# A change to a kernel

A Trainium2 kernel in raw Bass. Each change is traced through the code before it is run; then its result is given, and at the end why.

## The inputs

From the reference program:

~~~python
D_MODEL = 1024
BATCH = 1
SEQ = 512
DEPTH = 1
CHUNK = 64
N_META = 16
PAD = CHUNK - N_META
A_KDIM = 128
A_HEADS = D_MODEL // A_KDIM
A_FDIM = A_HEADS * A_KDIM
A_WIDTH = D_MODEL // 2
A_VDIM = A_WIDTH // A_HEADS
POOL_WINDOWS = (2, 4, 8, 16)
B_GROUPS = 4
B_WIDTH = D_MODEL // 2
B_GDIM = B_WIDTH // B_GROUPS
N_BRANCH = 2
SPLITS = (A_FDIM, 2 * A_FDIM, 2 * A_FDIM + A_WIDTH, 2 * A_FDIM + 2 * A_WIDTH,
          2 * A_FDIM + 2 * A_WIDTH + B_WIDTH, 2 * A_FDIM + 2 * A_WIDTH + B_WIDTH + D_MODEL)
IN_COLS = 2 * A_FDIM + 2 * A_WIDTH + B_WIDTH + N_BRANCH * D_MODEL
D_FF = ((8 * D_MODEL // 3 + 127) // 128) * 128
CONV_W = 3
EPS = 1e-6
DEPTH_2 = 2
HEAD_DIM = 64
N_Q_HEADS = 12
N_KV_HEADS_A = 4
N_MEM_HEADS = 4
N_MEM = 256
MIX_WIDTH = (N_Q_HEADS + N_MEM_HEADS) * HEAD_DIM
W_IN_A = (N_Q_HEADS + 2 * N_KV_HEADS_A + N_MEM_HEADS) * HEAD_DIM
W_IN_B = (3 * N_Q_HEADS + N_MEM_HEADS) * HEAD_DIM
WINDOW = 128
BLOCK = 128
GRID_W = 64
NA_ROWS_MAX = 8
NA_COLS = 16
def setup_inputs(seed=0):
    out = dict(first_inputs(seed))
    for name, value in second_inputs(seed + 1).items():
        if name != "x":
            out[name + "_2"] = value
    return out
def setup_inputs(seed=0):
    import zlib
    import numpy as np
    out = dict(_drawn_inputs(seed))
    spreads = {}
    factors = {'b_f': 8.0,
     'head_norm_g': 2.733,
     'conv_b': 8.0,
     'norm_mix_2': 6.479,
     'norm_ffn_2': 2.726,
     'norm_mem_2': 8.0,
     'norm_final_2': 2.875,
     'sink_a_2': 4.831}
    for name, (base, spread) in spreads.items():
        noise = np.random.default_rng([zlib.crc32(name.encode()), seed]).standard_normal(out[name].shape)
        drawn = base * np.exp(spread * noise) if base else spread * noise
        out[name] = __import__('jax').numpy.asarray(drawn.astype(out[name].dtype))
    for name, factor in factors.items():
        out[name] = (out[name] * factor).astype(out[name].dtype)
    return out
~~~

## The kernel

This version passes the check below. Parts that the changes do not touch are left out, as marked.

~~~python
from contextlib import ExitStack
import concourse.bass as bass
from concourse import mybir
from concourse.alu_op_type import AluOpType as ALU
ACT = mybir.ActivationFunctionType
AX = mybir.AxisListType
F32 = mybir.dt.float32
F32R = mybir.dt.float32r
U8 = mybir.dt.uint8
P = 128
D = 1024
KD = D // P
SEQ = 512
META = 16
T1 = META + SEQ
# ... lines 16 to 18 left out
VD = 64
# ... lines 20 to 27 left out
HD = 64
QH = 12
KVA = 4
MH = 4
AH = QH + MH
NMEM = 256
GRID_R, GRID_C = 8, 64
BC = GRID_C // 4
NEG = -1e30
SLOT = FH * P
UNIT = KD * P
def columns():
    at, n = {}, 0
    for name, width in (("lb0", 8), ("lb1", 8), ("norm1", 8), ("b_f", 8), ("head_g", 4), ("pool_scale", 4),
                        ("norm2", 8), ("conv_w", 3 * FT), ("conv_b", FT), ("final_g", 8), ("mix_g", 16),
                        ("ffn_g", 16), ("mem_g", 8), ("out_g", 8), ("sink", QH)):
        at[name] = n
        n += width
    at["all"] = n
# ... lines 47 to 54 stand in the diff
    return at
def build(nc, t):
    pc, cc = columns(), constant_columns()
    ctx = ExitStack()
    with ctx:
        def sem(name):
            return ctx.enter_context(nc.semaphore(name))
        fixed = [(nc.sbuf_usable_end - nc.sbuf_bytes_remaining + 31) // 32 * 32]
        def sb(at, name, shape, dt=F32):
            size = 1 if dt == U8 else 4
            for n in shape[1:]:
                size *= n
            x = nc.alloc_sbuf_tensor_at(name, shape, dt, offset=at[0])
# ... lines 68 to 75 stand in the diff
        tiny = sb(fixed, "tiny", [P, 1])
        minus = sb(fixed, "minus", [P, 4])
        tails = [fixed[0] + 4 * SLOT * i + 4 * UNIT for i in (0, 1, 4, 5)]
        raw = [sb(fixed, f"raw{i}", [P, SLOT]) for i in range(2)]
        w_at = [fixed[0] + 4 * SLOT * i for i in range(2)]
        w_hi = [sb(fixed, f"w_hi{i}", [P, SLOT], F32R) for i in range(2)]
        w_lo = [sb(fixed, f"w_lo{i}", [P, SLOT], F32R) for i in range(2)]
        H = sb(fixed, "H", [P, KD, T1])
        z_hi = sb(fixed, "z_hi", [P, KD, T1], F32R)
        z_lo = sb(fixed, "z_lo", [P, KD, T1], F32R)
        region = fixed[0]
        at = [region]
# ... lines 88 to 95 left out
        at = [first_rows]
# ... lines 97 to 102 left out
        at = [scratch]
# ... lines 104 to 111 left out
        at = [scratch + 5 * 4 * T1]
# ... lines 113 to 115 left out
        at = [region + 2 * HEADS * 4 * T1]
        mix_hi = sb(at, "mix_hi", [P, KD, T1], F32R)
        mix_lo = sb(at, "mix_lo", [P, KD, T1], F32R)
        at = [region]
# ... lines 120 to 123 left out
        si = sb(at, "si", [P, T1])
        gv = sb(at, "gv", [P, T1])
        ffn_end = at[0]
# ... lines 127 to 132 stand in the diff
        memory_end = at[0]
# ... lines 134 to 141 stand in the diff
        neg_max = [sb(at, f"neg_max{i}", [P, 4]) for i in range(3)]
        row_sum = [sb(at, f"row_sum{i}", [P, 4]) for i in range(3)]
        sink_exp = [sb(at, f"sink_exp{i}", [P, 4]) for i in range(3)]
# ... lines 145 to 152 stand in the diff
        v_tok = sb(at, "v_tok", [P, 4, QH * HD])
        assert at[0] <= scratch
        scaled_heads = [sb([scratch + i * 4 * 2 * T1], f"scaled_heads{i}", [P, 2, SEQ]) for i in range(2)]
        att_scale = sig
        first_bias = sb([scratch], "bias0", [P, GRID_R * (48 + 32 + 32)])
        ls_first = sb([scratch + 2 * 4 * T1], "ls0", [P, 4, 3 * P])
        assert 4 * 4 * 3 * P <= 3 * 4 * T1
        ls_second = [sb([tails[b]], f"ls1_{b}", [P, 3 * P]) for b in range(4)]
        rpb_raw = [sb([w_at[i] + 4 * UNIT], f"rpb_raw{i}", [P, GRID_R, 48]) for i in range(2)] + [rpb_last]
        assert at[0] <= scratch
# ... lines 163 to 170 stand in the diff
        pin_hi, pin_lo = ([sb([region + slot * 4 * T1], f"pin_{kind}{g}", [P, T1], F32R) for g, slot in enumerate(slots)]
                          for kind, slots in (("hi", (1, 3, 6, 11)), ("lo", (2, 5, 7, 15))))
        at = [scratch]
# ... lines 174 to 178 left out
        X = [sb(at, f"X{i}", [P, T1]) for i in range(3)]
# ... lines 180 to 195 left out
        ident = con[:, cc["ident"]:cc["ident"] + P]
        ones = con[:, cc["ones"]:cc["ones"] + P]
        pair_ones = con[:, cc["pair_ones"]:cc["pair_ones"] + P]
        restart = con[:, cc["restart"]:cc["restart"] + T1]
        eps = con[:, cc["eps"]:cc["eps"] + 1]
# ... lines 201 to 217 left out
        used = sem("used")
# ... lines 219 to 237 left out
            def at(self, name, count):
                return self.sems[name], count + self.base[name]
        def rounds(prefix, *counts, start={}):
            sems = stage(prefix, *counts[0])
            base, out = {n: start.get(n, 0) for n in sems}, []
            for c in counts:
                out.append(Round(sems, dict(base)))
                for n in sems:
                    base[n] += c[n]
            return out
# ... lines 248 to 252 left out
        n2, norm_a0, norm_f0, norm_a1, norm_f1 = rounds("late", late_counts, twice, late_counts,
# ... lines 254 to 257 left out
        f1, *ffn2 = rounds("ffn", ffn_counts, {**ffn_counts, "conv": 0}, {**ffn_counts, "conv": 0})
        masks_ready = sem("masks_ready")
# ... lines 260 to 270 stand in the diff
        STREAM = [("qf", 16, UNIT), ("v", 4, UNIT), ("pinog", 8, UNIT), ("gates", 16, UNIT), ("branch", 8, UNIT),
                  ("out", 8, UNIT)]
# ... lines 273 to 277 left out
        for l in range(2):
            STREAM += [(f"qk{l}", (10, 14)[l], UNIT), (f"v{l}", (2, 8)[l], (UNIT, 2 * 384)[l]),
# ... lines 280 to 282 left out
        UNITS, WIDTHS = {}, []
        for name, count, width in STREAM:
# ... lines 285 to 305 left out
        def banks(i):
            return (ps[1][:, 1, :], ps[2][:, 0, :], ps[2][:, 1, :])[i % 3]
# ... lines 308 to 312 left out
        def first_scale(column, rows=P):
# ... lines 314 to 316 left out
        def ls(r, b):
            return (ls_first[:, b, :], ls_second[b][:, :], ls_third[:, b, :])[r]
        def memory_bank(m, c=0):
            i, b = (2, m % 4) if m % 4 < 2 else ((3, 1)[m // 4], c)
            return ps[i][:, b, 0:NMEM]
# ... lines 322 to 333 left out
        def last_bank(m, half=0):
# ... lines 335 to 342 left out
        def key_block(memory, b, j):
            return j if memory else max(b - 1, 0) + j
        def head_steps(eng, step, first=0):
# ... lines 346 to 375 left out
        def _(sp):
# ... lines 377 to 443 left out
            def bias_load(h, r):
                sp.wait_ge(*atts[1].at("bias", h - 2))
                for rq in range(GRID_R):
                    rows = slice(GRID_R - 1 - rq, 2 * GRID_R - 1 - rq)
# ... lines 448 to 450 left out
            for l in range(2):
# ... lines 452 to 455 left out
                for i in range(qkw // (2 * P)):
                    if l == 1 and 2 <= i < 5:
                        sp.wait_ge(used, n + 2)
# ... lines 459 to 483 left out
        def _(pool):
# ... lines 485 to 488 left out
            for name, count in ATT_START.items():
                pool.nop().then_inc(atts[0][name], count)
# ... lines 491 to 523 left out
            def head(h):
# ... lines 525 to 531 left out
            def low(src, hi, lo, done):
                pool.tensor_tensor(lo, src, hi.bitcast(F32), ALU.subtract).then_inc(done, 1)
# ... lines 534 to 545 left out
                        low(gv[:, 0:tokens], g_hi[:, j, 0:tokens], g_lo[:, j, 0:tokens], s["lo"])
                    with pool.Fori(0, FH) as j:
                        body(j)
# ... lines 549 to 559 stand in the diff
                            pool.wait_ge(*s.at("ls", 4 * h - 8))
                        pool.tensor_tensor(bias[l][r][:, 0:3 * P], att_con[:, 0:3 * P],
                                           con[:, bass.ds(cc["slopes"] + h, 1)].to_broadcast([P, 3 * P]),
                                           ALU.mult).then_inc(s["bias"], 1)
                    else:
                        pool.wait_ge(rpb_loaded[r], 128 * g + 128)
                        pool.wait_ge(*s.at("ls", 4 * h - 8))
                        at_ = 0
                        for v, (first, n) in enumerate(((1, 2), (0, 3), (0, 2))):
# ... lines 569 to 576 left out
                        x.then_inc(s["bias"], 1)
                biases(0, 0, 0)
                biases(1, 0, 1)
                pool.wait_ge(used, UNITS[f"out{l}"] + 2)
# ... lines 581 to 583 left out
            pool.wait_ge(last["rows"], KD - 1)
# ... lines 585 to 590 left out
        def _(act):
            def split_hi(n, s, width=UNIT):
                act.wait_ge(w_loaded[s], (n - s) * 8 + 16)
                act.wait_ge(used, n + 1)
                act.activation(w_hi[s][:, 0:width], raw[s][:, 0:width], ACT.Copy).then_inc(hi_done, 1)
# ... lines 596 to 622 left out
            act.activation(z_hi[:, :, 0:META], z_meta[:, :, :], ACT.Copy).then_inc(n1["hi"], 1)
# ... lines 624 to 638 left out
            def late_scale(s, tokens, into=row_scale):
                act.wait_ge(*s.at("wide", 1))
                act.activation(shaped(tokens, into), psv(tokens, 3), ACT.Copy).then_inc(s["copied"], 1)
            n = UNITS["qf"]
            def qf_step(h):
                split_hi(n + 2 * h + 2, 0)
                act.wait_ge(used, n + 2 * h + 3)
                act.activation(two(sig[:, :]), out528(0), ACT.Sigmoid).then_inc(qs["sig"], 1)
                split_hi(n + 2 * h + 3, 1)
                act.wait_ge(used, n + 2 * h + 4)
# ... lines 649 to 652 left out
            def logarithms(h):
                act.wait_ge(mx["scan"], h + 1)
                act.activation(lf[:, :], qf[:, 2 * h + 1, :], ACT.Ln, scale=lbc[:, 1, h:h + 1],
                               bias=lbc[:, 0, h:h + 1]).then_inc(mx["ln"], 1)
            def log_keys(h):
                act.wait_ge(mx["sub"], LEVELS * h)
                act.wait_ge(mx["k"], h + 1)
                act.activation(B[:, :], kk[:, :], ACT.Ln, bias=tiny[:, :]).then_inc(mx["log_k"], 1)
# ... lines 661 to 704 left out
            def head(h):
# ... lines 706 to 734 left out
                act.activation(kdt[:, 1:, :], chunked(ps[2][:, 1, P:], 3), ACT.Copy).then_inc(mx["kdt"], 1)
# ... lines 736 to 738 left out
                act.wait_ge(used, n + 2 * h + 4)
                act.activation(two(gates[:, HEADS + h, :]), out528(1), ACT.Copy).then_inc(ps_free[1], 1)
                if h + 1 < HEADS:
                    split_hi(n + 2 * h + 3, 1)
            def taken(p):
                act.wait_ge(mx["o"], 2 * p + 3)
                act.activation(qf[:, 4 * p, META:], ps[3][:, 0, :], ACT.Copy).then_inc(mx["o_read"], 1)
                act.activation(qf[:, 4 * p, 0:META], ps[3][:, 1, 96:96 + META], ACT.Copy).then_inc(mx["o_read"], 1)
# ... lines 747 to 749 left out
            def inverse(p, i):
                act.wait_ge(oas["sum"], p + 1)
# ... lines 752 to 754 left out
                act.activation(qf[:, 4 * p + 2, :], qf[:, 4 * p + 2, :], ACT.Exp, scale=-0.5).then_inc(oas["inv"], 1)
# ... lines 756 to 758 left out
            for p in range(3):
                act.wait_ge(oas["z"], p + 1)
                act.activation(z_hi[:, p, :], qf[:, 4 * p, :], ACT.Copy).then_inc(oas["hi"], 1)
# ... lines 762 to 766 left out
            act.activation(z_hi[:, 3, :], qf[:, 12, :], ACT.Copy).then_inc(oas["hi"], 1)
            n = UNITS["branch"]
            for i in range(4):
                for s in range(2):
# ... lines 771 to 776 left out
                    act.activation(mix_hi[:, m, :], zt[s][:, :], ACT.Copy).then_inc(brs["hi"], 1)
            def residual_squares(name, tokens, sems, g=None, g2=None, order=None):
                n, freed = UNITS[name], FREED[name]
                def one(m, s, width):
                    if sems:
                        act.wait_ge(ps_free[s], freed[s] + 2 + m // 2)
                        hi, x, square = z_hi[:, m, 0:tokens], h_tile(tokens, m), sq[s][:, 0:tokens]
                        if order:
# ... lines 785 to 787 left out
                            act.activation(blocked(z), x, ACT.Identity, scale=g(m)).then_inc(sems["z"], 1)
                            act.wait_ge(*sems.at("z", m + 1))
                            act.activation(hi, z, ACT.Copy).then_inc(sems["z_hi"], 1)
                        elif g:
                            act.activation(hi, x, ACT.Identity, scale=g(m)).then_inc(sems["z_hi"], 1)
# ... lines 793 to 822 left out
            def merged_squares():
                n, freed, sums = UNITS["down_b"], FREED["down_b"], norm_a0
                for u, (kind, m) in enumerate(MERGED):
                    act.wait_ge(used, n + u + 3)
                    split_hi(n + u + 2, (n + u) % 2, WIDTHS[n + u + 2])
                    if kind == "down":
# ... lines 829 to 831 left out
                        act.activation(z_hi[:, m, 0:SEQ], x, ACT.Identity, scale=lbc[:, 4, m:m + 1])\
# ... lines 833 to 835 left out
                        act.activation(sq[i][:, 0:SEQ], x, ACT.Square).then_inc(sums["sq"], 1)
                        act.activation((ur, vr)[i][:, 0:SEQ], x, ACT.Square, scale=vec("final_g", m))\
# ... lines 838 to 846 stand in the diff
                    elif m == 6 and kind == "mem":
                        act.wait_ge(*sums.at("inv", 9))
                        act.activation(stat[:, 7, 0:4], stat[:, 6, 0:4], ACT.Sqrt).then_inc(sums["root"], 1)
            def last_squares():
                n, freed = UNITS["down1_b"], FREED["down1_b"]
                def rows(m):
                    act.wait_ge(last["turned"], m + 1)
                    act.activation(out_rows[:, :, m * P:(m + 1) * P],
                                   last_bank(m).rearrange("p (c f) -> p c f", c=CHUNKS), ACT.Copy)\
                       .then_inc(last["rows"], 1)
# ... lines 857 to 872 left out
                for half in range(2):
# ... lines 874 to 882 left out
                    for i in range(2):
                        c = 2 * half + i
                        act.activation(out_rows[:, c, DONE:], last_bank(KD - 1, half)[:, i * P:(i + 1) * P],
                                       ACT.Identity, scale=last_scale(c)).then_inc(last["out_act"], 1)
            def ffn(tag, tokens, s, norm, own, before=None, between=None, **scales):
                for b, half in enumerate("ab"):
# ... lines 889 to 892 left out
                    def body(j, width, first=False):
# ... lines 894 to 907 left out
                        act.activation(g_hi[:, j, 0:tokens], gv[:, 0:tokens], ACT.Copy).then_inc(s["hi"], 1)
# ... lines 909 to 919 left out
                    elif b and tag == "":
# ... lines 921 to 925 left out
            def layer(l):
                n, freed = UNITS[f"qk{l}"], FREED[f"qk{l}"]
# ... lines 928 to 941 stand in the diff
                    split_hi(n + m + 2, half, WIDTHS[n + m + 2])
                    if m == 0 and l == 1:
                        late_scale(norm_a[l], SEQ, att_scale)
                    elif m == 0:
# ... lines 946 to 964 stand in the diff
                    for c in range(2):
                        x = act.activation(v_tok[:, c, half * width:(half + 1) * width],
                                           v_bank(l, half, c)[:, 0:width], ACT.Identity, scale=token_scale(l, c))
                    x.then_inc(atts[l]["va"], 1)
                def exps(h, r, memory, blocks):
                    for b in blocks:
                        lo, width = span(memory, b)
                        act.activation(ls(r, b)[:, lo:lo + width], ls(r, b)[:, lo:lo + width], ACT.Exp,
                                       bias=neg_max[r][:, b:b + 1], accum_out=row_sum[r][:, b:b + 1])\
                           .then_inc(s["exp"], 1)
                def copy(h, memory, b):
# ... lines 976 to 978 left out
                    act.activation(pts[b % 2][:, 0:width], ps[3][:, b % 2, 0:width], ACT.Copy).then_inc(s["pa"], 1)
                def step(h, r, n_, g):
                    mid, back = 1 <= n_ <= AH, 2 <= n_ < AH + 2
                    memory = n_ - 1 >= QH
                    if back:
                        copy(h - 2, n_ - 2 >= QH, 0)
                    if mid:
                        act.wait_ge(*s.at("neg", h))
                        if l == 0 and not memory:
                            act.activation(sink_exp[(r + 2) % 3][:, :], neg_max[(r + 2) % 3][:, :], ACT.Exp,
                                           bias=vec("sink", h - 1))
# ... lines 990 to 1006 left out
                for k in range(KD):
                    act.wait_ge(*s.at("turned", k + 1))
                    act.activation(mix_hi[:, k, 0:SEQ], turn_bank(k), ACT.Copy).then_inc(s["hi"], 1)
# ... lines 1010 to 1017 left out
        def _(dve):
            def split_lo(n, s, width=UNIT):
                dve.wait_ge(hi_done, n + 1)
                dve.tensor_tensor(w_lo[s][:, 0:width], raw[s][:, 0:width], w_hi[s][:, 0:width].bitcast(F32),
                                  ALU.subtract).then_inc(lo_done, 1)
# ... lines 1023 to 1054 left out
            dve.tensor_tensor(z_meta[:, :, :], z_meta[:, :, :],
                              par[:, pc["norm1"]:pc["norm1"] + KD].rearrange("p (k o) -> p k o", o=1)
                                 .to_broadcast([P, KD, META]), ALU.mult).then_inc(n1["meta_z"], 1)
# ... lines 1058 to 1124 left out
            def keys(h):
# ... lines 1126 to 1201 left out
            def head(h):
# ... lines 1203 to 1207 left out
                def take(h, l):
# ... lines 1209 to 1212 left out
                    taken = sc[:, :].rearrange("p (c n s h) -> p c n s h", c=4, s=2, h=w)[:, :, :, 1, :]
# ... lines 1214 to 1371 left out
            def merged_residual():
# ... lines 1373 to 1391 left out
                for u, (kind, m) in enumerate(MERGED):
# ... lines 1393 to 1408 left out
                    elif m % 4 == 3:
                        dve.wait_ge(used, n + u + 3)
                        l, bank = m // 4, (3, 1)[m // 4]
# ... lines 1412 to 1416 left out
            def last_residual():
# ... lines 1418 to 1428 left out
                for half in range(2):
                    c, lo = 2 * half, half * HALF_SEQ
                    tile = H[:, KD - 1, META + lo:META + lo + HALF_SEQ]
                    dve.wait_ge(used, n + KD + 2 + half)
# ... lines 1433 to 1439 left out
                    dve.wait_ge(last["sum"], half + 1)
# ... lines 1441 to 1452 left out
                    dve.wait_ge(last["rows"], KD - 1)
                    dve.tensor_scalar(out_rows[:, c, 0:DONE], out_rows[:, c, 0:DONE], last_scale(c), 1.0,
                                      ALU.mult, ALU.mult).then_inc(last["out_dve"], 1)
            def ffn(tag, tokens, s, norm, own, before=None, between=None, **scales):
                for b, half in enumerate("ab"):
# ... lines 1458 to 1461 left out
                    def body(j, width, first=False):
# ... lines 1463 to 1469 left out
                        dve.wait_ge(used, n + 2 * j + 3)
# ... lines 1471 to 1494 left out
                        dve.wait_ge(used, n + 2 * j + 4)
# ... lines 1496 to 1521 left out
            def layer(l):
                s = atts[l]
                n, freed = UNITS[f"qk{l}"], FREED[f"qk{l}"]
                first_key, keys = 6, (2, 6)[l]
# ... lines 1526 to 1545 stand in the diff
                    dve.tensor_tensor(lo, tile, hi.bitcast(F32), ALU.subtract).then_inc(s["q_lo"], 1)
                pairs = (5, 7)[l]
                if l:
# ... lines 1549 to 1555 stand in the diff
                        dve.wait_ge(*norm_a[l].at("copied", 1))
# ... lines 1557 to 1562 stand in the diff
                    for c in range(2, 4):
                        x = dve.tensor_scalar(v_tok[:, c, half * width:(half + 1) * width],
                                              v_bank(l, half, c)[:, 0:width], token_scale(l, c), 1.0,
                                              ALU.mult, ALU.mult)
                    x.then_inc(s["vd"], 1)
                if l == 0:
                    dve.wait_ge(att_loaded, 16)
                def scored(h, b):
                    dve.wait_ge(*s.at("s", 4 * h + (b + 1)))
                def biased(h, r, b):
                    lo, width = span(False, b)
                    at_ = (0, 2 * P, 2 * P, 5 * P)[b] if l else lo
# ... lines 1575 to 1587 stand in the diff
                    dve.wait_ge(*s.at("y", 4 * h + (b - 1)))
                    dve.tensor_copy(pts[1][:, 0:width], ps[3][:, 1, 0:width]).then_inc(s["pd"], 1)
                def negated(h, r):
                    if l == 0:
                        dve.scalar_tensor_tensor(neg_max[r][:, :], row_max[r][:, :], vec("sink", h), minus[:, :],
                                                 ALU.max, ALU.mult).then_inc(s["neg"], 1)
                    else:
                        dve.scalar_tensor_tensor(neg_max[r][:, :], row_max[r][:, :], -2.0, row_max[r][:, :],
                                                 ALU.mult, ALU.add).then_inc(s["neg"], 1)
                def front_blocks(h, blocks):
                    dve.wait_ge(*s.at("bias", h + 1))
                    dve.wait_ge(*s.at("scaled", 2 * pairs))
                    for b in blocks:
                        scored(h, b)
                        biased(h, h, b)
                    if 3 in blocks:
                        dve.wait_ge(*s.at("ls", 4 * h + 4))
                        negated(h, h)
                def step(h, r, n_, g):
# ... lines 1607 to 1617 stand in the diff
                            dve.tensor_tensor(row_sum[rb][:, :], row_sum[rb][:, :], sink_exp[rb][:, :], ALU.add)\
# ... lines 1619 to 1657 stand in the diff
                            dve.scalar_tensor_tensor(neg_max[r][:, :], row_max[r][:, :], -2.0, row_max[r][:, :],
                                                     ALU.mult, ALU.add).then_inc(s["neg"], 1)
                for half in range((1, 2)[l]):
                    count, width = ((2, KVA * HD), (4, 384))[l]
                    final = half == (0, 1)[l]
                    for i in range(count):
                        m = count * half + i
                        if final:
                            first = 8 * i // count
# ... lines 1667 to 1671 left out
                for k in range(KD):
                    dve.wait_ge(*s.at("hi", k + 1))
                    dve.tensor_tensor(mix_lo[:, k, 0:SEQ], turn_bank(k), mix_hi[:, k, 0:SEQ].bitcast(F32),
                                      ALU.subtract).then_inc(s["lo"], 1)
# ... lines 1676 to 1683 left out
        def _(pe):
# ... lines 1685 to 1700 left out
            def gemm(name, tokens, count, hi, lo, kt=KD, tile_ready=None, outs_of=None, after_unit=None, in_unit=None):
                n, freed = UNITS[name], FREED[name]
                def pair(i, tile_ready):
                    for s in range(2):
# ... lines 1705 to 1724 left out
                        x.then_inc(used, 1)
# ... lines 1726 to 1836 left out
            def scores(h, tt, x, l=None):
# ... lines 1838 to 1841 left out
                bank = ps[2][:, tt % 2, :]
# ... lines 1843 to 1845 left out
                for c in range(CHUNKS):
                    lo = META + c * P
                    if x is None:
                        out, queries = bank[:, c * P:(c + 1) * P], rhs[:, lo:lo + P]
                    else:
                        out = bank[:, c * P // 2:(c + 1) * P // 2].rearrange("p (n h) -> p n h", h=2 ** l)
                        queries = right_halves(rhs[:, lo:lo + P], l)
# ... lines 1853 to 1875 left out
            def outputs(h):
# ... lines 1877 to 1879 left out
                rows = slice(h % 2 * VD, (h % 2 + 1) * VD)
# ... lines 1881 to 1991 left out
            def last_gemm(tile_ready):
# ... lines 1993 to 2009 left out
                for m in range(KD - 1):
# ... lines 2011 to 2027 left out
                    x.then_inc(used, 1)
                pe.wait_ge(ps_free[1], freed[1] + 4)
                pe.wait_ge(lo_done, n + KD + 2)
                for half in range(2):
# ... lines 2032 to 2041 left out
                    x.then_inc(used, 1)
                sums(1)
                turn(KD - 1, 1, 2)
            def merged_gemm(tile_ready):
# ... lines 2046 to 2063 left out
                def keys(u, m):
                    s, outs = (n + u) % 2, [(memory_bank(m), 0, NMEM)]
                    pe.wait_ge(mem_keys, 2 * (m // 4))
# ... lines 2067 to 2073 left out
                def values(u, m):
# ... lines 2075 to 2078 left out
                    for kk_ in range(4):
# ... lines 2080 to 2085 left out
                        if (m, kk_) == (6, 1):
# ... lines 2087 to 2091 left out
                            y.then_inc(norm_a0["sum"], 1)
# ... lines 2093 to 2096 left out
                for u, (kind, m) in enumerate(MERGED):
# ... lines 2098 to 2103 left out
                    x.then_inc(used, 1)
# ... lines 2105 to 2112 left out
            def layer(l):
                if l == 0:
                    def first_ready(k):
# ... lines 2116 to 2118 left out
                        elif k == 7:
# ... lines 2120 to 2124 left out
                n, freed, s = UNITS[f"v{l}"], FREED[f"out{l}"], atts[l]
                count, kt, width = ((2, 4, KVA * HD), (4, 2, 384))[l]
                def scores(h, r, n_, b, kv):
# ... lines 2128 to 2142 stand in the diff
                        pe.wait_ge(*s.at("va", 1))
                        pe.wait_ge(*s.at("vd", 1))
                    if l == 0 or half:
# ... lines 2146 to 2148 left out
                    for i in range(count):
                        pe.wait_ge(lo_done, n + count * half + i + 3)
                        for kk_ in range(kt):
# ... lines 2152 to 2159 left out
                            if final:
                                h, block = divmod(kt * i + kk_, 4)
                                if k == 0:
                                    pe.wait_ge(*s.at("q_lo", (8, 12)[l]))
                                pe.wait_ge(*s.at("ls", 4 * h + (block - 2)))
                                scores(h, h, h, block, (0, h)[l])
                        x.then_inc(used, 1)
                def turn(h, r, memory, b):
                    _, width = span(memory, b)
                    lo = span(memory, b)[0]
                    pe.wait_ge(*s.at("exp", 4 * h + (b + 1)))
# ... lines 2171 to 2189 left out
                def step(h, r, n_, g):
                    front, back = n_ < AH, 2 <= n_ < AH + 2
                    kv, back_kv, last_kv = (h, h - 2, h - 3) if l else (g, g - 1 if r < 2 else g, g - 1)
                    rb, memory = (r + 1) % 3, n_ - 2 >= QH
                    if n_ == 2:
                        pe.wait_ge(*s.at("va", (1, 2)[l]))
                        pe.wait_ge(*s.at("vd", (1, 2)[l]))
                    for b in range(4):
                        if front:
                            pe.wait_ge(*s.at("ls", 4 * h + (b - 2)))
                        if back:
                            turn(h - 2, rb, memory, b)
                        if front:
                            scores(h, r, n_, b, kv)
                        if b == 0 and n_ >= 3:
# ... lines 2205 to 2212 stand in the diff
                    if k == 7:
                        pe.wait_ge(*s.at("lo", 1))
                    for c in range(4):
                        x = pe.transpose(turn_bank(k)[:, c * P:(c + 1) * P],
                                         y_heads[:, 2 * k, c * P:(c + 1) * P], ident)
# ... lines 2218 to 2222 left out
def constants():
    import numpy as np
    cc = constant_columns()
# ... lines 2226 to 2229 left out
    restart = np.ones(T1)
# ... lines 2231 to 2298 left out
~~~

## The check

Each version is built for the chip and then run in the instruction-level simulator with its race detector on. The run must end, and the outputs must be finite and agree with the reference within bounds. A version can fail by a data race, a semaphore race, a deadlock, NaN or inf, wrong values, a read of memory that it has not written, or a refusal by the build. The simulator fills memory that was never written with NaN and refuses most reads of bytes that still belong to an earlier tile.

## Change 1, to the kernel above

~~~diff
--- before.py
+++ after.py
@@ -47,8 +47,8 @@
     return at
 def constant_columns():
     at, n = {}, 0
-    for name, width in (("ident", P), ("ones", P), ("pair_ones", P), ("restart", T1), ("first_counts", 64),
-                        ("eps", 1), ("slopes", QH)):
+    for name, width in (("ident", P), ("ones", P), ("eps", 1), ("slopes", QH), ("pair_ones", P), ("restart", T1),
+                        ("first_counts", 64)):
         at[name] = n
         n += width
     at["all"] = n
@@ -68,8 +68,10 @@
             at[0] += (size + 31) // 32 * 32
             return x
         par = sb(fixed, "par", [P, pc["all"]])
+        early_con = (fixed[0] + 4 * cc["pair_ones"] + 31) // 32 * 32
         con = sb(fixed, "con", [P, cc["all"]])
         masks = sb(fixed, "masks", [P, LEVELS, P], U8)
+        assert early_con + 4 * GRID_R * (48 + 32 + 32) <= fixed[0]
         lbc = sb(fixed, "lbc", [P, 5, KD])
         stat = sb(fixed, "stat", [P, 13, 6])
         carrier = sb(fixed, "carrier", [P, 1])
@@ -127,6 +129,10 @@
         mem_rows = sb(at, "mem_rows", [P, 2, D])
         mem_square = sb(at, "mem_square", [P, D])
         mem_stat = sb(at, "mem_stat", [P, 3, 2])
+        k_lo_unused = region + 4 * SEQ * (AH + QH + KVA)
+        at = [k_lo_unused]
+        mk_raw = sb(at, "mk_raw", [P, 2 * MH, NMEM])
+        spare_bias = at[0]
         mz_hi = sb(at, "mz_hi", [P, KD, NMEM], F32R)
         mz_lo = sb(at, "mz_lo", [P, KD, NMEM], F32R)
         ur, vr = cv[0], cv[1]
@@ -134,8 +140,8 @@
         assert at[0] <= scratch
         out_rows = sb([ffn_end], "out_rows", [P, CHUNKS, D])
         at = [scratch + 5 * 4 * T1]
-        mk_at = at[0]
-        mk = sb(at, "mk", [P, 2 * MH, NMEM])
+        mk_hi = sb(at, "mk_hi", [P, MH, NMEM], F32R)
+        mk_lo = sb(at, "mk_lo", [P, MH, NMEM], F32R)
         mv = sb(at, "mv", [P, 2 * 2, NMEM])
         att_con = sb(at, "att_con", [P, 3 * P + 3 * 48])
         row_max = [sb(at, f"row_max{i}", [P, 4]) for i in range(3)]
@@ -145,8 +151,7 @@
         rsum = [sb(at, f"rsum{i}", [P, 4]) for i in range(3)]
         rpb_last = sb(at, "rpb_raw2", [P, GRID_R, 48])
         at = [region]
-        q_pair = sb(at, "q_pair", [P, QH, SEQ], F32R)
-        q_mem = sb(at, "q_mem", [P, MH, SEQ])
+        q_pair = sb(at, "q_pair", [P, AH, SEQ], F32R)
         y_heads = sb([region], "y_heads", [P, AH, SEQ])
         k_hi = sb(at, "k_hi", [P, QH, SEQ], F32R)
         k_lo = sb(at, "k_lo", [P, QH, SEQ], F32R)
@@ -163,8 +168,7 @@
         at = [fixed[0] - 2 * 4 * KD * T1]
         ls_third = sb(at, "ls2", [P, 4, 3 * P])
         last_bias = sb(at, "bias2", [P, GRID_R * (48 + 32 + 32)])
-        k_lo_unused = region + 4 * SEQ * (AH + QH + KVA)
-        bias = [(first_bias, sb([(k_lo_unused, mk_at)[l]], f"bias1_{l}", [P, GRID_R * (48 + 32 + 32)]), last_bias)
+        bias = [(first_bias, sb([(spare_bias, early_con)[l]], f"bias1_{l}", [P, GRID_R * (48 + 32 + 32)]), last_bias)
                 for l in range(2)]
         pts = [sb(at, f"pts{i}", [P, 3 * P]) for i in range(2)]
         assert at[0] <= fixed[0]
@@ -260,11 +264,11 @@
         mem_loaded, mem_step, mem_turned = sem("mem_loaded"), sem("mem_step"), sem("mem_turned")
         mem_hi, mem_lo = sem("mem_hi"), sem("mem_lo")
         mem_keys, mem_values = sem("mem_keys"), sem("mem_values")
-        att_counts = {"zero": 1, "scaled": 10, "q_hi": 8, "q_lo": 8, "va": 1, "vd": 1, "s": 4 * AH, "ls": 4 * AH, "max": 4 * MH, "neg": AH, "exp": 4 * AH, "t": 4 * AH,
+        att_counts = {"mk_hi": 1, "mk_lo": 1, "scaled": 10, "q_hi": 10, "q_lo": 10, "va": 1, "vd": 1, "s": 4 * AH, "ls": 4 * AH, "neg": AH, "exp": 4 * AH, "t": 4 * AH,
                       "pa": 3 * AH, "pd": AH, "y": 4 * AH, "sum": QH, "inv": AH, "out": AH, "bias": QH,
                       "turned": KD, "hi": KD, "lo": KD}
         ATT_START = {"s": 12, "ls": 12, "t": 12, "pa": 1, "pd": 1, "y": 2, "out": 3, "bias": 3}
-        atts = rounds("att", att_counts, {**att_counts, "sum": 0, "scaled": 14, "q_hi": 12, "q_lo": 12, "va": 2, "vd": 2}, start=ATT_START)
+        atts = rounds("att", att_counts, {**att_counts, "sum": 0, "scaled": 14, "q_hi": 14, "q_lo": 14, "va": 2, "vd": 2}, start=ATT_START)
         last = stage("last", "sq", "acc", "z", "turned", "rows", "add", "sum", "root", "inv", "out_dve", "out_pool", "out_act")
         rpb_loaded = [sem(f"rpb_loaded{i}") for i in range(3)]
         att_loaded, out_sent = sem("att_loaded"), sem("out_sent")
@@ -549,11 +553,8 @@
             ffn_low(f1, SEQ)
             for l in range(2):
                 s = atts[l]
-                pool.wait_ge(used, UNITS[f"qk{l}"] + 2)
-                pool.memset(q_mem[HD:, :, :], 0.0).then_inc(s["zero"], 1)
-                pool.wait_ge(*s.at("zero", 1))
                 pool.wait_ge(att_loaded, 16)
-                pool.wait_ge(*s.at("q_lo", (8, 12)[l]))
+                pool.wait_ge(*s.at("q_lo", (9, 13)[l]))
                 def biases(h, g, r):
                     if l == 0:
                         if h >= 3:
@@ -838,9 +839,10 @@
                            .then_inc(sums["sq"], 1)
                     elif m % 4 < 2:
                         head = MH * (m // 4) + 2 * (m % 4)
-                        act.activation(mk[:, head, :], memory_bank(m), ACT.Copy)
-                        for j in range(2):
-                            x = act.activation(mk[j * HD:(j + 1) * HD, head + 1, :], memory_bank(m)[HD:, :], ACT.Copy)
+                        for i in range(2):
+                            for j in range(2):
+                                x = act.activation(mk_raw[j * HD:(j + 1) * HD, head + i, :],
+                                                   memory_bank(m)[i * HD:(i + 1) * HD, :], ACT.Copy)
                         x.then_inc(mem_keys, 1)
                     if m == 5 and kind == "mem":
                         late_root(sums, SEQ)
@@ -928,14 +930,15 @@
                 queries, keys, s = 6, (2, 6)[l], atts[l]
                 def rounded_heads(m):
                     act.wait_ge(*s.at("scaled", m + 1))
-                    if m < queries:
-                        hi, tile = q_pair[0:HD, 2 * m:2 * m + 2, :], scaled_heads[m % 2][0:HD, :, :]
+                    if m < queries or m >= queries + keys:
+                        head = 2 * m if m < queries else 2 * (m - keys)
+                        hi, tile = q_pair[0:HD, head:head + 2, :], scaled_heads[m % 2][0:HD, :, :]
                     else:
                         hi, tile = k_hi[:, 2 * (m - queries):2 * (m - queries) + 2, :], scaled_heads[m % 2][:, :, :]
                     act.activation(hi, tile, ACT.Copy).then_inc(s["q_hi"], 1)
                 for m in range(queries + keys + 2):
                     half = m % 2
-                    if 1 <= m <= queries + keys:
+                    if m:
                         rounded_heads(m - 1)
                     if m == 0 and l == 1:
                         late_root(norm_a[l], SEQ)
@@ -946,19 +949,20 @@
                         act.wait_ge(*norm_a0.at("wide", 2))
                         act.activation(att_scale[:, 0:SEQ], ps[3][:, 1, :], ACT.Copy).then_inc(norm_a0["copied"], 1)
                     act.wait_ge(used, n + m + 3)
-                    if 2 <= m < queries + keys:
+                    if m >= 2:
                         act.wait_ge(*s.at("q_lo", m - 1))
                     for j in range(2):
                         heads = ps[half][j * HD:(j + 1) * HD, 0:1, :]
-                        if m < queries:
-                            x = act.activation(scaled_heads[half][0:HD, j:j + 1, :], heads, ACT.Copy, scale=HD ** -0.5)
-                        elif m < queries + keys:
+                        if queries <= m < queries + keys:
                             for rows in (slice(0, HD), slice(HD, P)):
                                 x = act.activation(scaled_heads[half][rows, j:j + 1, :], heads, ACT.Copy)
                         else:
-                            head = 2 * (m - queries - keys) + j
-                            x = act.activation(q_mem[0:HD, head:head + 1, :], heads, ACT.Copy, scale=HD ** -0.5)
+                            x = act.activation(scaled_heads[half][0:HD, j:j + 1, :], heads, ACT.Copy, scale=HD ** -0.5)
                     x.then_inc(ps_free[half], 1)
+                    if m == 3:
+                        act.wait_ge(mem_keys, 4)
+                        act.activation(mk_hi[:, :, :], mk_raw[:, MH * l:MH * l + MH, :], ACT.Copy).then_inc(s["mk_hi"], 1)
+                rounded_heads(queries + keys + 1)
                 n = UNITS[f"v{l}"]
                 def values_taken(half, count, width):
                     act.wait_ge(used, n + count * (half + 1) + 2)
@@ -1526,20 +1530,16 @@
                 def scaled(m):
                     s_, pair = m % 2, m // 2
                     dve.wait_ge(ps_free[s_], freed[s_] + 2 + pair)
-                    if m < first_key:
-                        tiles, rows = scaled_heads[s_][0:HD, :, :], HD
-                    elif m < first_key + keys:
-                        tiles, rows = scaled_heads[s_][:, :, :], P
-                    else:
-                        head = 2 * (m - first_key - keys)
-                        tiles, rows = q_mem[0:HD, head:head + 2, :], HD
+                    rows = P if first_key <= m < first_key + keys else HD
+                    tiles = scaled_heads[s_][0:rows, :, :]
                     dve.tensor_tensor(tiles, tiles, att_scale[0:rows, 0:SEQ].rearrange("p (o n) -> p o n", o=1)
                                       .to_broadcast([rows, 2, SEQ]), ALU.mult).then_inc(s["scaled"], 1)
                 def rest_heads(m):
                     dve.wait_ge(*s.at("q_hi", m + 1))
-                    if m < first_key:
-                        tile, hi = scaled_heads[m % 2][0:HD, :, :], q_pair[0:HD, 2 * m:2 * m + 2, :]
-                        lo = q_pair[HD:, 2 * m:2 * m + 2, :]
+                    if m < first_key or m >= first_key + keys:
+                        head = 2 * m if m < first_key else 2 * (m - keys)
+                        tile, hi = scaled_heads[m % 2][0:HD, :, :], q_pair[0:HD, head:head + 2, :]
+                        lo = q_pair[HD:, head:head + 2, :]
                     else:
                         tile, hi = scaled_heads[m % 2][:, :, :], k_hi[:, 2 * (m - first_key):2 * (m - first_key) + 2, :]
                         lo = k_lo[:, 2 * (m - first_key):2 * (m - first_key) + 2, :]
@@ -1549,7 +1549,7 @@
                     late_mean(norm_a[l], SEQ)
                     late_inverse(norm_a[l], SEQ)
                 for m in range(2 * pairs):
-                    if 1 <= m <= first_key + keys:
+                    if m:
                         rest_heads(m - 1)
                     split_lo(n + m + 2, m % 2, WIDTHS[n + m + 2])
                     if m == 0:
@@ -1557,6 +1557,11 @@
                     scaled(m)
                     if l == 0 and m < KD:
                         final_scaled(m)
+                    if m == 4:
+                        dve.wait_ge(*s.at("mk_hi", 1))
+                        dve.tensor_tensor(mk_lo[:, :, :], mk_raw[:, MH * l:MH * l + MH, :], mk_hi[:, :, :].bitcast(F32),
+                                          ALU.subtract).then_inc(s["mk_lo"], 1)
+                rest_heads(2 * pairs - 1)
                 n = UNITS[f"v{l}"]
                 def values_taken(half, count, width):
                     dve.wait_ge(used, n + count * (half + 1) + 2)
@@ -1575,13 +1580,13 @@
                     dve.tensor_tensor_reduce(ls(r, b)[:, lo:lo + width], banks(r + b)[:, 0:width],
                                              bias[l][r][:, at_:at_ + width], 1.0, 3 * NEG, ALU.add, ALU.max,
                                              row_max[r][:, b:b + 1]).then_inc(s["ls"], 1)
-                def taken(h, r, b):
-                    dve.wait_ge(*s.at("s", 4 * h + (b + 1)))
-                    dve.tensor_copy(ls(r, b)[:, 0:NMEM], banks(r + b)[:, 0:NMEM]).then_inc(s["ls"], 1)
                 def largest(h, r, b):
-                    dve.wait_ge(*s.at("ls", 4 * h + (b + 1)))
-                    dve.tensor_reduce(row_max[r][:, b:b + 1], ls(r, b)[:, 0:NMEM], AX.X, ALU.max)\
-                       .then_inc(s["max"], 1)
+                    def pairs_of(x):
+                        return x.rearrange("p (j k) -> p j k", j=2)
+                    dve.tensor_tensor_reduce(pairs_of(ls(r, b)[:, 0:NMEM]), pairs_of(banks(r + b)[:, 0:NMEM]),
+                                             ones.rearrange("p (o k) -> p o k", o=1).to_broadcast([P, 2, P]),
+                                             1.0, 3 * NEG, ALU.mult, ALU.max, row_max[r][:, b:b + 1])\
+                       .then_inc(s["ls"], 1)
                 def copy(h, memory, b):
                     _, width = span(memory, b)
                     dve.wait_ge(*s.at("t", 4 * h + (b + 1)))
@@ -1607,11 +1612,12 @@
                     banded, front, back, done = n_ < QH, n_ < AH, 2 <= n_ < AH + 2, n_ >= 3
                     back_memory = n_ - 2 >= QH
                     rb = (r + 1) % 3
+                    summed = biased if banded else largest
                     if front:
                         dve.wait_ge(*s.at("t", 4 * h - 8))
                         if banded:
                             dve.wait_ge(*s.at("bias", h + 1))
-                            scored(h, 0)
+                        scored(h, 0)
                     if back:
                         dve.wait_ge(*s.at("exp", 4 * h - 4))
                         if l == 0 and not back_memory:
@@ -1619,39 +1625,26 @@
                                .then_inc(s["sum"], 1)
                             dve.wait_ge(*s.at("sum", h - 1))
                         dve.reciprocal(rsum[rb][:, :], row_sum[rb][:, :]).then_inc(s["inv"], 1)
-                    if banded:
-                        biased(h, r, 0)
+                    if front:
+                        summed(h, r, 0)
                         scored(h, 1)
-                    elif front:
-                        taken(h, r, 0)
-                        taken(h, r, 1)
                     if done:
                         dve.wait_ge(*s.at("inv", h - 2))
                         dve.wait_ge(*s.at("y", 4 * h - 8))
                         dve.tensor_tensor(y_slot(h - 3), chunked(y_bank(r), 4),
                                           rsum[r][:, :].rearrange("p (c o) -> p c o", o=1)
                                                        .to_broadcast([P, 4, HD]), ALU.mult).then_inc(s["out"], 1)
-                    if banded:
-                        biased(h, r, 1)
+                    if front:
+                        summed(h, r, 1)
                         scored(h, 2)
                         dve.memset(carrier[:, :], 0.0)
-                        biased(h, r, 2)
+                        summed(h, r, 2)
                         scored(h, 3)
-                    elif front:
-                        largest(h, r, 0)
-                        taken(h, r, 2)
-                        largest(h, r, 1)
-                        taken(h, r, 3)
-                        largest(h, r, 2)
                     if back:
                         copy(h - 2, back_memory, 3)
-                    if banded:
-                        biased(h, r, 3)
+                    if front:
+                        summed(h, r, 3)
                         dve.wait_ge(*s.at("ls", 4 * h + 4))
-                    elif front:
-                        largest(h, r, 3)
-                        dve.wait_ge(*s.at("max", 4 * (n_ - QH) + 4))
-                    if front:
                         if banded:
                             negated(h, r)
                         else:
@@ -2128,15 +2121,12 @@
                     memory = n_ >= QH
                     _, width = span(memory, b)
                     bank = banks(r + b)[:, 0:width]
-                    if memory:
-                        x = pe.matmul(bank, q_mem[:, n_ - QH, b * P:(b + 1) * P], mk[:, MH * l + n_ - QH, :],
-                                      start=True, stop=True)
-                    else:
-                        lo = key_block(False, b, 0) * P
-                        for keys, first in ((k_hi, True), (k_lo, False)):
-                            x = pe.matmul(bank, q_pair[:, n_, b * P:(b + 1) * P], keys[:, kv, lo:lo + width],
-                                          start=first, stop=not first)
-                    x.then_inc(s["s"], 1)
+                    lo = key_block(memory, b, 0) * P
+                    hi, rest_ = (mk_hi, mk_lo) if memory else (k_hi, k_lo)
+                    head = n_ - QH if memory else kv
+                    pe.matmul(bank, q_pair[:, n_, b * P:(b + 1) * P], hi[:, head, lo:lo + width], start=True, stop=False)
+                    pe.matmul(bank, q_pair[:, n_, b * P:(b + 1) * P], rest_[:, head, lo:lo + width],
+                              start=False, stop=True).then_inc(s["s"], 1)
                 for half in range((1, 2)[l]):
                     final = half == (0, 1)[l]
                     if l and half:
@@ -2205,8 +2195,8 @@
                             values(h - 3, r, n_ - 3 >= QH, 3, last_kv, n_ - 3)
                         elif b and back:
                             values(h - 2, rb, memory, b - 1, back_kv, n_ - 2)
-                pe.wait_ge(*s.at("scaled", (10, 14)[l]))
-                pe.wait_ge(*s.at("zero", 1))
+                pe.wait_ge(*s.at("q_lo", (10, 14)[l]))
+                pe.wait_ge(*s.at("mk_lo", 1))
                 head_steps(pe, step, 2)
                 pe.wait_ge(*s.at("out", AH))
                 for k in range(KD):
~~~

### Trace

1. Hunks in order.
   - `constant_columns`: column order only.
   - `early_con`, with an assert after `masks`.
   - `mk_raw` goes at `k_lo_unused`, `spare_bias` follows it, and `mz_hi`/`mz_lo` move behind.
   - `mk` becomes `mk_hi`/`mk_lo`.
   - `q_mem` is folded into `q_pair[AH]`.
   - `bias1_0` and `bias1_1` move.
   - Counts: `zero` and `max` go, `mk_hi` and `mk_lo` come, `q_hi`/`q_lo` become 10 and 14.
   - Pool: the memset goes, and the wait becomes 9/13.
   - Act: four copies into `mk_raw`, rounding of memory queries, `mk_hi`.
   - DVE: `rest_heads` for all m, `mk_lo`, `largest` fused.
   - PE: two matmuls per memory score, new waits.

2. Columns. ident 0, ones 128, eps 256, slopes 257 to 268, pair_ones 269, restart 397, first_counts 925, all 989. Printed readers go through `cc[...]`, and `constants()` begins with `cc = constant_columns()`; its filling lines are left out.

3. Does `bias1_1` fit? `early_con` is the con base + 1088 (1076 rounded up). The need is 8*112*4 = 3584, so it ends at 4672. con ends at 3968. With six mask levels (768 bytes) the sum is 4736, with seven more. `LEVELS` is left out; halving chunks of 64 or 128 gives six or seven, so the assert holds for both. The slice starts after slopes, so ident, ones, eps and slopes survive. The bytes lost are pair_ones, restart, first_counts and masks. Their printed names belong to the first block, which is finished when Pool passes `q_lo` 13 of layer 1.

4. Region bytes, relative to `region`. q_pair 0..32768, k_hi ..57344, k_lo ..81920, v_tok ..94208, and `assert at[0] <= scratch` covers that. `k_lo_unused` = 2048*32 = 65536. mk_raw 65536..73728, mz_hi ..81920, mz_lo ..90112, below 94208. Layer 0 k_lo uses four heads and ends at exactly 65536. `bias1_0` at 73728..77312 lies over mz_hi, whose last PE read is in the merged gemm, long before layer 0 reaches `q_lo` 9.

5. Does mk_raw overlap the memory rows? The lines before `si` are left out. With g_hi, g_lo, ub, three cv tiles, si and gv, ffn_end would be near 59104. mem_rows then runs to 67296, mem_square to 71392 and mem_stat to 71424, so about 5.9 KB overlaps mk_raw heads 0 to 5. The data chain orders the last use of the rows, squares and statistics before it, so the overlap is harmless.

6. Do heads 4..7 (69632..73728) survive until layer 1? Layer 0 writes k_lo only to 65536 and bias from 73728. mix_lo starts at 33792+16896 = 50688, and its k=7 row covers 65472..67520: that destroys heads 0 and 1, which are layer 0's and already spent. The ffn buffers end well below. In layer 1, k_lo heads 4,5 are written by `rest_heads(8)` and heads 6,7 by `rest_heads(9)`, in trips m=9 and 10. The reads of mk_raw are act m=3 and DVE m=4, and DVE waits `mk_hi` first. DVE's own later write follows on its strict FIFO after that read, and act's read is covered by the semaphore. The survival therefore holds by address and by order.

7. mk_hi/mk_lo: 4096 bytes each, the same 8192 bytes as the old `mk`; the old bias1_1 shared part of them and is now gone from there. Layer 1 rewrites mk_hi after layer 0's scores have been consumed by its output.

8. Contents. For m=0: i=0 copies bank rows 0..63 into both halves of head 0, and i=1 copies rows 64..127 into both halves of head 1. Starts are 0 or 64 with 64 rows. `mem_keys` still gets one per m in {0,1,4,5}, total 4, and act waits 4 before its read. q_pair holds high parts in rows 0..63 and low parts in 64..127, so the two matmuls give (hi+lo)·(k_hi+k_lo). Layer 0's head = 2*(m-2), so m=8 gives 12 and m=9 gives 14. Layer 1: 2*(m-6), so m=12 gives 12 and m=13 gives 14. All 16 are filled.

9. Pipeline, layer 0. Act m=0 has no rounding. m=5 rounds 4 after `scaled` 5. m=9 rounds 8, waits `q_lo` 8, then copies; afterwards `rounded_heads(9)` waits `scaled` 10. DVE m=8 does rest 7, giving `q_lo` 8 before act m=9 needs it. `scaled(9)` follows ps_free, and the final `rest_heads(9)` waits `q_hi` 10. Totals are 10, 10, 10; layer 1 gives 14 each. `mk_hi` at act m=3 comes after its ps_free increment, so DVE at m=4 has no cycle with it.

10. Is scaled_heads overwritten too soon? Tile 0 is 0..4096 of scratch, under bias0 (3584). Its last use is m=8 or m=12, released by `q_lo` 9 or 13, which is exactly Pool's wait. Tile 1 is 4224..8320, under ls_first (starting 4224). Its last readers are act's rounding, waited as `q_hi`, and DVE itself, ahead of `front_blocks` on one FIFO.

11. `largest`: output [P,2,128] in SBUF, input banks in PSUM, second input `ones` [P,1,128] broadcast in SBUF. Only one tensor comes from PSUM, which is what the Trainium skill's page on PSUM allows. It multiplies by the ones constant (fill lines left out; the name says 1.0) and takes the max over 256 values into row_max. The form is that of `biased` with one more dimension. `ls` still rises four per head, so PE's `4 * h + (b - 2)` keeps its meaning, and `ls` 4h+4 now also covers row_max before the negation. That replaces the removed `max` wait.

12. Does the earlier `scored(h, 0)` block a memory step? It stands before the `exp` wait, as in banded steps. PE reaches scores b=0 after `ls` 4h-2, already given in the previous step, and after `turn(h-2)`, whose exp comes from act on an older `neg`. b=1 and b=2 need `ls` 4h-1 and 4h, also given in the previous step, and b=3 needs `ls` 4h+1 from `summed` 0, given in order. No cycle. Remaining `zero` users: PE's wait and Pool's are both removed.

13. PE's first heads wait `q_lo` 8/12, which covers queries and keys. Memory scores come after `q_lo` 10/14 and `mk_lo` 1. Each group opens with start=True in its own bank.

14. Weighing: no fault found. The riskiest access is the layer 1 read of mk_raw heads 4..7 beneath k_lo, closed by `if m == 4: dve.wait_ge(*s.at("mk_hi", 1))` ahead of `rest_heads(8)`. What remains is in unprinted lines: `LEVELS`, late users of the reused constants, and the buffers beside the moved mz tiles. The forecast is a pass.

Verdict before the run: it passes the check (chance of passing: 82 in 100).

### Result

The version failed with a data race.

~~~text
RaceCondition: Single-core race (core 0)
WRITE(ls0_134) without proper synchronization with prior op READ(scaled_heads1_132) which is DVE instruction #868, but this WRITE is only synchronized with DVE instructions through #867.
Prior Instruction I-5194 : DVE TensorTensor wait:S[att_q_hi]>=10 out=[dt.float32r@q_pair_126_set+531456:[[8192, 64], [1, 1024]]] in=[dt.float32@scaled_heads1_132_set:[[1024, 64], [1, 1024]], dt.float32@q_pair_126_set+7168:[[8192, 64], [1, 1024]]] op=AluOpType.subtract  update:S[att_q_lo]++1
Current Instruction I-5199 : DVE TENSOR_TENSOR_REDUCE_ADD_MAX wait:S[att_s]>=13 out=[dt.float32@ls0_134_set+128:[[1536, 128], [1, 256]], dt.float32@row_max0_110_set:[[4, 128], [1, 1]]] in=[dt.float32@ps1_set+512:[[1024, 128], [1, 256]], dt.float32@bias0_133_set+128:[[896, 128], [1, 256]], -3000000000000000300000000000000, 1] isa_opcode=174 verify=True op_name=TENSOR_TENSOR_REDUCE_ADD_MAX rd1_en=True subdim=0 shape=CustomDveShape.TTSS imm2=0.0 row=1 perf_max=0 stateful=False 
~~~

## Trying a fix

The current instruction is DVE's `biased` on head 0, block 0. It writes `ls0`, at `scratch + 4224`. The prior one, #868, is `rest_heads(9)`, which reads `scaled_heads1` from the same bytes and increments `q_lo` to 10. Step 10 trusts queue order, but the detector asks for completion.

`front_blocks` waits only `scaled` 10, whose increment precedes #868; `s` 13 rests on PE's `q_lo` 8. Both were enough while memory queries went to `q_mem` and the last `rest_heads` was 7. The change added `rest_heads(2 * pairs - 1)` and left this wait.

DVE must wait `q_lo` 10, or 14 in layer 1, before its first `ls` write. `front_blocks` is the common place and serves both layers. In layer 1, `rest_heads(8)` over `mk_raw` is already ordered through `q_hi` 9 and `scaled` 9.

~~~diff
--- before.py
+++ after.py
@@ -1602,5 +1602,5 @@
                 def front_blocks(h, blocks):
                     dve.wait_ge(*s.at("bias", h + 1))
-                    dve.wait_ge(*s.at("scaled", 2 * pairs))
+                    dve.wait_ge(*s.at("q_lo", 2 * pairs))
                     for b in blocks:
                         scored(h, b)
~~~

`q_lo` 10 or 14 is the increment of the last `rest_heads`, so its read is complete before `ls0` is written. It follows `q_hi` 10 or 14 and thus the last `scaled`, so nothing is lost. DVE issues that subtraction before `front_blocks`, so no cycle appears, and no count or space changes. The remaining risk is a later fault that this race hid: the fused memory maximum, the reused constants, or `mk_raw` in layer 1. Chance of passing: 84 in 100.

The patched version passed the check.

The run confirms that waiting for `q_lo` 10 or 14 supplies the missing order, and no second fault showed; the patched version was not run on a chip. All of the change stays, and DVE's first `ls` write now waits for its own last subtraction. The cause's "DVE must wait `q_lo` 10" is too strong: PE's wait `(8, 12)[l]` before its first scores, raised to `(10, 14)[l]`, would also give the order through `s` (not run). "`front_blocks` waits only `scaled` 10" leaves out its wait for `bias`; through Pool that wait rests on `q_lo` 9, still one short of the last subtraction.

## Why change 1 failed

The rule, taken from the message, is that program order between two DVE instructions is no synchronisation: with no drain between them, the write must follow, directly or through other engines, a wait for a count that includes an increment raised by the last reader or by a later DVE compute instruction. Before the change the last two pairs went to `q_mem`, so the last reader of tile 1 was `rest_heads(7)` in layer 0, ahead of `scaled(9)`, and the wait for `scaled` covered it.

On a chip, harm is unlikely: the VectorE queue is strict FIFO, and this is a write after a read. The stale data measured on the Trainium skill's VectorE page is for reads after writes, and one intervening op removes it. This direction was not run on a chip.

The trace in hindsight. Step 10 went wrong. It found the exact overlap, "Tile 1 is 4224..8320, under ls_first (starting 4224)", then closed DVE's own read with "DVE itself, ahead of `front_blocks` on one FIFO", as if queue order counted as completion. It never quoted the guard, `dve.wait_ge(*s.at("scaled", 2 * pairs))`, nor asked which instruction raises the tenth `scaled`. Pool's wait had moved from `q_lo` 8 to 9 and PE's from `scaled` 10 to `q_lo` 10, which showed that the release point had shifted.

Step 6 leaned on the same FIFO argument for `mk_raw` under `k_lo`. Its conclusion holds, but by another chain: `scaled(5)` and later follow the `mk_lo` read, act's `rounded_heads` waits `scaled`, and `rest_heads(8)` waits `q_hi` 9. The bytes of heads 4..7 lie under `k_lo` heads 6 and 7, so `rest_heads(9)`, which waits `q_hi` 10, is the write that meets them.

Step 14's "no fault found" falls with step 10. It ranked unprinted lines as the remaining risk, while the deciding ones were all printed.

To carry over. When a change appends a later compute reader of a buffer whose bytes are reused, trace the waits that guard each reuse, even where the reader and the writer are on one engine, and check that, where no explicit drain or barrier stands between them, at least one chain of waits before the write rests on an increment raised by the new last reader or by a later compute instruction of its engine.
